# A change to a kernel

A Trainium2 kernel in raw Bass. Each change is traced through the code before it is run; then its result is given, and at the end why.

## The inputs

From the reference program:

~~~python
D_MODEL = 1024
BATCH = 1
SEQ = 1024
DEPTH = 1
DEC_BATCH = 8
DEC_SEQ = 8
PAST_LEN = 1024
PAGE_SIZE = 128
SB_HEADS = 8
SB_HEAD_DIM = 64
SB_WIDTH = SB_HEADS * SB_HEAD_DIM
SB_BLOCK = 128
SB_BIAS_INIT = -6.0
GLA_HEADS = 4
GLA_KEY_DIM = 64
GLA_VAL_DIM = 128
GLA_QK_WIDTH = GLA_HEADS * GLA_KEY_DIM
GLA_V_WIDTH = GLA_HEADS * GLA_VAL_DIM
GLA_GATE_RANK = 16
GLA_GATE_TEMP = 16.0
GLA_CHUNK = 16
MIX_WIDTH = SB_WIDTH + GLA_V_WIDTH
D_FF = 4 * D_MODEL
NORM_EPS = 1e-6
IN_SPLITS = (SB_WIDTH, SB_WIDTH, SB_WIDTH, GLA_QK_WIDTH, GLA_QK_WIDTH, GLA_V_WIDTH, GLA_V_WIDTH, GLA_GATE_RANK)
IN_WIDTH = 3 * SB_WIDTH + 2 * GLA_QK_WIDTH + 2 * GLA_V_WIDTH + GLA_GATE_RANK
kernel_name = "stickbreak_gla_hybrid_step"
_drawn_inputs = setup_inputs
def setup_inputs(seed: int = 0) -> dict:
    key = jax.random.key(seed)
    ks = jax.random.split(key, 24)
    n_pages = PAST_LEN // PAGE_SIZE
    n_used = DEC_BATCH * n_pages
    n_phys = n_used + max(1, n_used // 4)
    f32 = jnp.float32
    nrm = lambda k, s, sc: jax.random.normal(k, s, f32) * sc
    perm = jax.random.permutation(ks[7], n_phys)[:n_used].astype(jnp.int32)
    return {
        "x_prompt": nrm(ks[0], (BATCH, SEQ, D_MODEL), 1.0),
        "x_sample": nrm(ks[1], (DEC_BATCH, DEC_SEQ, D_MODEL), 1.0),
        "c_prompt": nrm(ks[2], (BATCH, D_MODEL), 1.0),
        "c_sample": nrm(ks[3], (DEC_BATCH, D_MODEL), 1.0),
        "cache_k": nrm(ks[4], (DEPTH, n_phys, PAGE_SIZE, SB_HEADS, SB_HEAD_DIM), 1.0),
        "cache_v": nrm(ks[5], (DEPTH, n_phys, PAGE_SIZE, SB_HEADS, SB_HEAD_DIM), 1.0),
        "state_gla": nrm(ks[6], (DEPTH, DEC_BATCH, GLA_HEADS, GLA_KEY_DIM, GLA_VAL_DIM), 0.3),
        "page_table": perm.reshape(DEC_BATCH, n_pages),
        "w_ada": nrm(ks[8], (DEPTH, D_MODEL, 6 * D_MODEL), 0.5 * D_MODEL ** -0.5),
        "b_ada": nrm(ks[9], (DEPTH, 6 * D_MODEL), 0.01),
        "g_mix": 1.0 + nrm(ks[10], (DEPTH, D_MODEL), 0.02),
        "w_in": nrm(ks[11], (DEPTH, D_MODEL, IN_WIDTH), D_MODEL ** -0.5),
        "b_sb": SB_BIAS_INIT + nrm(ks[20], (DEPTH, SB_HEADS), 0.5),
        "w_gla_gate": nrm(ks[12], (DEPTH, GLA_GATE_RANK, GLA_QK_WIDTH), GLA_GATE_RANK ** -0.5),
        "b_gla_gate": nrm(ks[13], (DEPTH, GLA_QK_WIDTH), 0.01),
        "g_gla_out": 1.0 + nrm(ks[14], (DEPTH, GLA_VAL_DIM), 0.02),
        "w_out": nrm(ks[15], (DEPTH, MIX_WIDTH, D_MODEL), MIX_WIDTH ** -0.5),
        "g_ffn": 1.0 + nrm(ks[16], (DEPTH, D_MODEL), 0.02),
        "w_up": nrm(ks[17], (DEPTH, D_MODEL, D_FF), D_MODEL ** -0.5),
        "w_down": nrm(ks[18], (DEPTH, D_FF, D_MODEL), D_FF ** -0.5),
        "g_final": 1.0 + nrm(ks[19], (D_MODEL,), 0.02),
    }
def setup_inputs(seed=0):
    import zlib
    import numpy as np
    out = dict(_drawn_inputs(seed))
    spreads = {}
    factors = {'cache_k': 3.261,
     'b_sb': 7.384,
     'b_gla_gate': 8.0,
     'g_gla_out': 26.539,
     'g_ffn': 6.151,
     'g_final': 7.956}
    for name, (base, spread) in spreads.items():
        noise = np.random.default_rng([zlib.crc32(name.encode()), seed]).standard_normal(out[name].shape)
        drawn = base * np.exp(spread * noise) if base else spread * noise
        out[name] = __import__('jax').numpy.asarray(drawn.astype(out[name].dtype))
    for name, factor in factors.items():
        out[name] = (out[name] * factor).astype(out[name].dtype)
    return out
~~~

## The kernel

This version passes the check below. Parts that the changes do not touch are left out, as marked.

~~~python
from contextlib import ExitStack, contextmanager
import concourse.bass as bass
from concourse import mybir
F32 = mybir.dt.float32
F32R = mybir.dt.float32r
BF16 = mybir.dt.bfloat16
ALU = mybir.AluOpType
ACT = mybir.ActivationFunctionType
P = 128
D = 1024
KD = D // P
TP = 1024
NSEQ, NEW = 8, 8
TS = NSEQ * NEW
T = TP + TS
NT = TP // P
PAGE = 128
NPAGE = 8
HEADS, HD = 8, 64
SB = HEADS * HD
GH, GK, GV = 4, 64, 128
# ... lines 22 to 28 left out
PANEL = 256
NMOD = 1 + NSEQ
CHUNKS = [(0, 384), (384, 384), (768, 320)]
SUB = 32
# ... lines 33 to 35 left out
ROW_KG = ROW_QG + GH * GK
ROW_VG = ROW_KG + GH * GK
ROW_RG = ROW_VG + GH * GV
ROW_A = ROW_RG + GH * GV
LAST = IN_W - P
VEC_B = 2 * KD + 3
# ... lines 42 to 48 stand in the diff
        self.offsets, self.names, self.kept = {}, {}, []
        self.psum = ctx.enter_context(nc.psum_tensor("psum", [P, 8, 512], F32))
        self.bank = [self.psum[:, i, :] for i in range(8)]
# ... lines 52 to 65 left out
    def sb(self, name, shape, dt=F32, ctx=None):
        made = (ctx or self.ctx).enter_context(self.nc.sbuf_tensor(name, shape, dt))
        size = 1
        for n in shape[1:]:
            size *= n
        self.offsets[name] = self.nc.sbuf_base - 4 * size
        self.names[id(made)] = name
        self.kept.append(made)
        return made
    def over(self, name, size, dt, tensor, at=0):
        offset = self.offsets[self.names[id(tensor)]] + 4 * at
        return self.nc.alloc_sbuf_tensor_at(name, [P, size], dt, offset=offset)[:]
    def at(self, name, rows, size, dt, offset):
        made = self.nc.alloc_sbuf_tensor_at(name, [rows, size], dt, offset=offset)[:]
        self.offsets[name] = offset
        return made
    def named(self, made, name):
        self.names[id(made)] = name
        self.kept.append(made)
        return made
    def sem(self, name):
        return self.nc.alloc_semaphore(name=name)
    @contextmanager
    def part(self):
        before = self.nc.snapshot_sems()
# ... lines 91 to 102 left out
class Panels:
    def __init__(self, g, ctx, tag, buffers=None, first=None, split=None):
        self.raw = buffers.raw if buffers else [first or g.sb(f"{tag}_raw0", [P, KD, PANEL], ctx=ctx), g.sb(f"{tag}_raw1", [P, KD, PANEL], ctx=ctx)]
# ... lines 106 to 113 stand in the diff
    def load(self, dma, src, cols, s):
        dma.dma_start(self.raw[s][:], src[:, cols].rearrange("(k p) c -> p k c", p=P)).then_inc(self.loaded[s], 16)
    def first_hi(self, act):
        act.wait_ge(self.loaded[0], 16)
        act.copy(self.hi[0][:], self.raw[0][:]).then_inc(self.hi_done, 1)
    def first_lo(self, pool):
        pool.wait_ge(self.hi_done, 1)
        pool.tensor_tensor(self.lo[0][:], self.raw[0][:], self.hi[0][:], ALU.subtract).then_inc(self.lo_done, 1)
def condition(pe, g, bank, w, k0, n, cols=slice(0, 512)):
    for k in range(k0, k0 + n):
        q = k % 4 * QUAD
        last = pe.matmul(bank[q:q + QUAD, cols], g.cT[:, k, :], w[:, k - k0, :], start=(k < 4), stop=(k >= 4),
                         skip_group_check=True)
# ... lines 127 to 129 left out
        last = pe.matmul(bank[:, c0 + m * NMOD:c0 + (m + 1) * NMOD], rows[:, m * P:(m + 1) * P], g.gather[:],
                         start=True, stop=True, skip_group_check=True)
# ... lines 132 to 140 left out
class FirstNorm:
# ... lines 142 to 150 left out
        self.s_x = [g.sem(f"n1_x{i}_loaded") for i in range(9)]
# ... lines 152 to 156 left out
        self.s_hi = g.sem("n1_hi")
# ... lines 158 to 160 left out
        self.s_lo = g.sem("n1_lo")
        self.order = [0, 1, 2, 3, 4, 5, 8, 6, 7]
    def buffers(self, banks, tmp, junk):
# ... lines 164 to 175 left out
        t0, tw = CHUNKS[c]
        return k, slice(t0, min(t0 + tw, TP)), min(tw, TP - t0)
    def at(self, i):
        return self.order.index(i) + 1
# ... lines 180 to 197 left out
    def turn(self, pe, u, first):
        c, k = self.UNITS[u]
        bank = self.bank(u)
        tiles = [8] if c == 3 else [t for t in range(3 * c, 3 * c + 3) if t < 8]
        pe.wait_ge(self.s_xn, max(self.at(t) for t in tiles))
        if u - len(self.banks) >= first:
            pe.wait_ge(self.s_lo, u - len(self.banks) + 1)
        if c == 3:
            for k in range(KD):
                last = pe.transpose(bank[:, k * TS:(k + 1) * TS], self.x[8][:, k * P:(k + 1) * P], self.g.ident[0:TS, 0:TS])
        else:
            for i, t in enumerate(tiles):
                last = pe.transpose(bank[:, i * P:(i + 1) * P], self.x[t][:, k * P:(k + 1) * P], self.g.ident[:])
        last.then_inc(self.s_tr, 1)
# ... lines 212 to 215 left out
        k, cols, w = self.span(u)
# ... lines 217 to 230 left out
        k, cols, w = self.span(u)
# ... lines 232 to 241 left out
    def samples(self, dve, u):
# ... lines 243 to 246 left out
        hi, lo = g.op_hi[:, :, TP:T], g.op_lo[:, :, TP:T]
# ... lines 248 to 256 left out
def stage_start(g, w_in, n1):
    nc, io = g.nc, g.io
    NCH = 2 * D // 512
    with ExitStack() as ctx:
        sb = lambda *a: g.sb(*a, ctx=ctx)
        cx = sb("ada_cx", [P, KD, NMOD])
        w = [sb(f"ada_w{i}", [P, KD, 512])[:] for i in range(2)] + [n1.late.rearrange("p (k c) -> p k c", k=KD)]
        both = sb("ada_rows", [P, 2, 512])
# ... lines 265 to 280 left out
        s_mm = g.sem("ada_chunk_summed")
# ... lines 282 to 284 left out
        with nc.Block() as block:
# ... lines 286 to 324 left out
            def _(act):
                at = 0
# ... lines 327 to 399 left out
def three_products(pe, out, w_hi, w_lo, x_hi, x_lo, k, nk):
    pe.matmul(out, w_hi, x_hi, start=(k == 0), stop=False)
    pe.matmul(out, w_hi, x_lo, start=False, stop=False)
    return pe.matmul(out, w_lo, x_hi, start=False, stop=(k == nk - 1))
def stage_project_in(g, w, hT_hi, hT_lo, n1, vst, ahead):
    nc, io = g.nc, g.io
# ... lines 406 to 409 left out
    N9 = NT + 1
# ... lines 411 to 416 left out
        return max(j for j, (q, _, _) in enumerate(groups) if q == p) + 1
# ... lines 418 to 425 left out
    with ExitStack() as ctx:
# ... lines 427 to 431 left out
        nx, bc = (free[:, i * 2 * T:(i + 1) * 2 * T].rearrange("p (m t) -> p m t", m=2) for i in range(2))
# ... lines 433 to 441 left out
        s_mm = g.sem("in_group_summed")
        s_ev = [g.sem("in_act_evacuated"), g.sem("in_dve_evacuated")]
        s_kt = g.sem("in_k_turned")
        s_kc = [g.sem("in_k_act_copied"), g.sem("in_k_dve_copied")]
        s_out = [g.sem(f"in_stage{i}_stored") for i in range(4)]
# ... lines 447 to 452 left out
        with nc.Block() as block:
# ... lines 454 to 510 left out
            def _(pe):
# ... lines 512 to 514 left out
                def turn(u):
                    f, b = turns[u]
                    if u >= 2:
                        pe.wait_ge(s_kc[u % 2], u // 2)
                    if b == 0:
                        evacuated(pe, feature_end(f))
                    for i in range(4 * b, min(4 * b + 4, N9)):
                        m = P if i < NT else TS
                        last = pe.transpose(g.bank[NB + u % 2][0:m, (i - 4 * b) * P:(i - 4 * b + 1) * P], stg[f % 4][:, i * P:i * P + m], g.ident[:])
                    last.then_inc(s_kt, 1)
# ... lines 525 to 623 left out
            def _(act):
# ... lines 625 to 631 left out
                def split(j):
# ... lines 633 to 665 left out
        sb = lambda *a: g.sb(*a, ctx=ctx)
# ... lines 667 to 673 left out
        self.loaded = [g.sem(f"pa_qk{i}_loaded") for i in range(2)]
# ... lines 675 to 679 left out
        self.s_c = g.sem("pa_constants")
    def streamed(self, ctx):
        g = self.g
        sb = lambda *a: g.sb(*a, ctx=ctx)
# ... lines 684 to 731 left out
class FirstSample:
    W_BYTES = 4 * KD * P
    def __init__(self, g):
        self.g = g
        self.offsets = {"k": g.offsets["in_raw0"], "hi": g.offsets["in_hi1"], "lo": g.offsets["in_lo1"],
                        "raw": RAW_AT, "table": RAW_AT + self.W_BYTES}
        shaped = lambda t: t.rearrange("p (k c) -> p k c", k=KD)
        self.k = shaped(g.at("sa_k0", P, NPAGE * SB, F32, self.offsets["k"]))
        self.hi = shaped(g.at("pg_hi0", P, KD * P, F32R, self.offsets["hi"]))
        self.lo = shaped(g.at("pg_lo0", P, KD * P, F32R, self.offsets["lo"]))
        self.raw = shaped(g.at("pg_raw0", P, KD * P, F32, self.offsets["raw"]))
# ... lines 743 to 746 left out
        self.s_hi = g.sem("pg_hi_done")
        self.s_lo = g.sem("pg_first_lo_done")
    def load(self, sp):
        io = self.g.io
# ... lines 751 to 758 left out
    def split_lo(self, pool):
        pool.wait_ge(self.s_hi, 1)
        pool.tensor_tensor(self.lo, self.raw, self.hi, ALU.subtract).then_inc(self.s_lo, 1)
class GatedAhead:
    def __init__(self, g):
        self.g = g
        at, size = GATED_AT, 2 * T
        shaped = []
# ... lines 767 to 769 left out
        self.k, self.q, self.bc = shaped
        self.s0 = g.at("gl_s0", P, NSEQ * GH * GV, F32, at).rearrange("p (s h v) -> p s h v", s=NSEQ, h=GH)
# ... lines 772 to 780 left out
    def zero(self, pool):
        pool.memset(self.s0, 0.0).then_inc(self.s_z, 1)
    def load(self, sp):
        g, io = self.g, self.g.io
        sp.dma_start(self.bc, g.logdecay).then_inc(self.s_bc, 16)
# ... lines 786 to 791 left out
        for h, rows in enumerate((slice(0, GK), slice(GK, P))):
            for m in range(2):
                sp.dma_start(self.s0[rows, :, 2 * m + h, :], states[h, m]).then_inc(self.s_s0, 16)
class FirstOut:
# ... lines 796 to 807 stand in the diff
    def split_lo(self, dve):
        dve.wait_ge(self.s_hi, 1)
        dve.tensor_tensor(self.lo, self.raw[:], self.hi, ALU.subtract).then_inc(self.s_lo, 1)
# ... lines 811 to 815 left out
def stage_project_gla_and_sample_attention(g, prompt, s_vl, ahead):
    nc, io = g.nc, g.io
# ... lines 818 to 821 left out
    with ExitStack() as ctx:
        sb = lambda *a: g.sb(*a, ctx=ctx)
        sb("sa_k0_room", [P, NPAGE, SB])
        raw1, kT = sb("pg_raw1", [P, KD, P]), sb("sa_kT", [P, 2, 4, P])
# ... lines 826 to 835 left out
        raw, whi, wlo = [ahead.raw, raw1], [ahead.hi, whi1], [ahead.lo, wlo1]
# ... lines 837 to 863 left out
        s_hi = ahead.s_hi
        s_lo = g.sem("pg_lo_done")
        s_mm = g.sem("pg_chunk_summed")
        s_ev = g.sem("pg_chunk_evacuated")
        s_st = [g.sem(f"pg_stage{i}_stored") for i in range(2)]
        s_c = g.sem("sa_constants")
        s_cd = g.sem("sa_dve_constants")
        s_kt = g.sem("sa_k_transposed")
# ... lines 872 to 878 left out
        s_x = g.sem("sa_sums_subtracted")
# ... lines 880 to 894 left out
        with nc.Block() as block:
# ... lines 896 to 958 left out
            def _(pe):
# ... lines 960 to 1059 left out
                for s in range(NSEQ):
                    if s > 0:
                        turn_weights(s - 1)
                    first = dense(s, [0])
                    if s == 0:
                        pieces(first, KD + 1)
                        first = dense(s, [1])
# ... lines 1067 to 1206 left out
def stage_prompt_attention(g, ops, gated):
# ... lines 1208 to 1215 left out
    HALF = slice(0, HD), slice(HD, P)
# ... lines 1217 to 1226 left out
    def first(u):
# ... lines 1228 to 1235 left out
        sb = lambda *a: g.sb(*a, ctx=ctx)
# ... lines 1237 to 1435 left out
def stage_gla(g, first_out, gated):
    nc, io = g.nc, g.io
    NSUB = P // SUB
    MID = SUB // 2 - 1
    QS = GK ** -0.5
    HALF = slice(0, GK), slice(GK, P)
    with ExitStack() as ctx:
        sb = lambda *a: g.sb(*a, ctx=ctx)
        first = first_out.raw
        k, q, bc, s0 = gated.k, gated.q, gated.bc, gated.s0
        st = sb("gl_state", [P, GH, GV])
# ... lines 1447 to 1457 left out
        fin = [fin2[:, i] for i in range(2)]
        ki = [sb(f"gl_ki{i}", [P, 2, NSUB, P]) for i in range(2)]
# ... lines 1460 to 1471 left out
        spare = sb("gl_sample_operands", [P, 2, 1024])
# ... lines 1473 to 1483 left out
        NADA = 4 * D // 512
# ... lines 1485 to 1492 left out
        s_c = g.sem("gl_constants")
# ... lines 1494 to 1497 left out
        s_D = g.sem("gl_ki_diff_by_vector")
        s_ki = g.sem("gl_ki_done")
        s_kt = g.sem("gl_kend_transposed")
# ... lines 1501 to 1504 left out
        s_sc = g.sem("gl_scored")
        s_cl = g.sem("gl_clamped")
        s_pt = g.sem("gl_masked")
        s_oo = g.sem("gl_o")
# ... lines 1509 to 1514 left out
        s_ot = g.sem("gl_on_transposed")
# ... lines 1516 to 1522 stand in the diff
        s_qd = g.sem("gl_qdec_done")
# ... lines 1524 to 1527 left out
        s_x = g.sem("gl_sample_dve")
# ... lines 1529 to 1531 left out
        N9 = NT + 1
        def tile(i):
            return slice(i * P, i * P + (P if i < NT else TS))
# ... lines 1535 to 1538 left out
        with nc.Block() as block:
            @block.sync
            def _(sp):
# ... lines 1542 to 1551 left out
                def weights(i):
                    at_least(sp, s_am, BEFORE[i] + 1)
                    if i in (10, 11):
                        sp.wait_ge(s_oo, 1)
                    sp.dma_start(wa[SLOT[i]], modulation_quarter(io, i)).then_inc(s_wa[SLOT[i]], 16)
                sp.dma_start(vs[:], g.vgnat[tile(NT)]).then_inc(s_vs, 16)
# ... lines 1558 to 1564 left out
                for n in range(N9):
# ... lines 1566 to 1568 left out
                    if n + 2 < NT:
                        load_v(n + 2)
                    if n < NADA - 2:
                        weights(4 * (n + 2) + 2)
                        weights(4 * (n + 2) + 3)
                    if 3 <= n + 2 < N9:
# ... lines 1575 to 1590 stand in the diff
                pool.memset(qi[0][:], 0.0).then_inc(s_z, 1)
                pool.memset(qi[1][:], 0.0).then_inc(s_z, 1)
                pool.memset(qs[:], 0.0).then_inc(s_z, 1)
                pool.memset(tri[:], 1.0).then_inc(s_c, 1)
                pool.memset(tri8[:], 1.0).then_inc(s_c, 1)
                pool.memset(rowm[:], 1.0).then_inc(s_c, 1)
                pool.memset(colm[:], 1.0).then_inc(s_c, 1)
                pool.wait_ge(s_c, 4)
                def keep(out, pattern, base, mult):
                    pool.affine_select(out=out, in_=out, compare_op=ALU.is_ge, fill=0.0, base=base,
                                       pattern=pattern, channel_multiplier=mult).then_inc(s_c, 1)
# ... lines 1602 to 1606 left out
                pool.wait_ge(s_c, 8)
# ... lines 1608 to 1610 left out
                def fin_lo(n):
                    cols = tile(nth(n))
# ... lines 1613 to 1619 stand in the diff
                def ada_rows(i):
                    act.wait_ge(s_am, 4 * i + 4)
                    at_least(act, s_at, i - 1)
                    act.copy(arow[i % 2][:], ADA[i]).then_inc(s_ar, 1)
                act.wait_ge(gated.s_bc, 16)
                act.activation(kinv, bc[:, :, TP:T], ACT.Exp, scale=GATE).then_inc(s_a, 1)
                act.activation(nx[:, :, TP:T], bc[:, :, TP:T], ACT.Exp, scale=-GATE).then_inc(s_a, 1)
# ... lines 1627 to 1632 left out
                act.activation(dec[:, :, NT:], bc[:, :, TP + NEW - 1:T:NEW], ACT.Exp, scale=-GATE).then_inc(s_a, 1)
# ... lines 1634 to 1683 left out
                def fin_hi(n):
                    act.wait_ge(s_fin, n + 1)
                    act.copy(g.op_hi[:, GH:2 * GH, tile(nth(n))], fin[n % 2][:, :, 0:size(n)]).then_inc(s_fh, 1)
                key_exps(0)
# ... lines 1688 to 1698 stand in the diff
                    normed(n)
                    if n + 1 < NT:
# ... lines 1701 to 1704 left out
                    if n == NT - 1:
                        act.wait_ge(s_qd, 3 * NT)
# ... lines 1707 to 1709 left out
            def _(dve):
# ... lines 1711 to 1715 left out
                def end_distances(n, w, t0):
                    b = bc[:, :, t0:t0 + n * w].rearrange("k m (n w) -> k m n w", w=w)
                    return dve.tensor_tensor(kend[:, :, t0:t0 + n * w].rearrange("k m (n w) -> k m n w", w=w), b,
                                             b[:, :, :, w - 1:w].to_broadcast([P, 2, n, w]), ALU.subtract)
                def middle_distances(m, t0, t1):
                    b = bc[:, m, t0:t1].rearrange("k (n w) -> k n w", w=SUB)
                    return dve.tensor_tensor(nx[:, m, t0:t1].rearrange("k (n w) -> k n w", w=SUB), b,
                                             b[:, :, MID:MID + 1].to_broadcast([P, (t1 - t0) // SUB, SUB]), ALU.subtract)
                pre(end_distances(NSEQ, NEW, TP))
# ... lines 1725 to 1730 stand in the diff
                    dve.wait_ge(s_at, i + 1)
                    add_bias(dve, g, ADA[i], 0, 2 * KD + 4 * i, 4).then_inc(s_ae, 1)
# ... lines 1733 to 1741 left out
                dve.scalar_tensor_tensor(out=nx[:, :, TP:T], in0=nx[:, :, TP:T], scalar=QS, in1=q[:, :, TP:T],
                                         op0=ALU.mult, op1=ALU.mult).then_inc(s_x, 1)
                def masked_queries():
                    dve.wait_ge(s_x, 1)
                    dve.wait_ge(s_c, 11)
                    for m in range(2):
                        pre(dve.tensor_tensor(qm[:, m], nx[:, m, TP:T].rearrange("k (o t) -> k o t", o=1).to_broadcast([P, NSEQ, TS]),
                                              colm, ALU.mult))
                def rest_distances():
                    end_distances(NT - 1, P, P).then_inc(s_rd, 1)
                    for m in range(2):
                        middle_distances(m, P, TP).then_inc(s_rd, 1)
# ... lines 1754 to 1767 stand in the diff
                        dve.scalar_tensor_tensor(out=ki[i % 2][:, m], in0=ki[i % 2][:, m], scalar=BIG,
                                                 in1=k[:, m:m + 1, tile(i)].to_broadcast([P, NSUB, P]),
                                                 op0=ALU.min, op1=ALU.mult).then_inc(s_ki, 1)
                    if i >= 2:
                        dve.wait_ge(s_oo, i)
# ... lines 1773 to 1777 left out
                    dve.scalar_tensor_tensor(out=qdec[i % 2][:], in0=eb[i % 2][:], scalar=QS, in1=q[:, :, tile(i)],
                                             op0=ALU.mult, op1=ALU.mult).then_inc(s_qd, 1)
                    for h in range(2):
                        dve.scalar_tensor_tensor(out=qi[i % 2][HALF[h], :, h, :], in0=nx[HALF[h], :, tile(i)], scalar=QS,
                                                 in1=q[HALF[h], :, tile(i)], op0=ALU.mult, op1=ALU.mult).then_inc(s_qd, 1)
                def scores(i):
                    rows = size(i)
                    s = SC[i % 2][0:rows].rearrange("k (h t) -> k h t", h=GH)[:, :, 0:rows]
                    p = pt[i % 2][0:rows, :, 0:rows]
                    dve.wait_ge(s_sc, i + 1)
                    if i >= 2:
                        dve.wait_ge(s_oo, i - 1)
                    dve.tensor_scalar(p, s, BIG, -BIG, ALU.min, ALU.max).then_inc(s_cl, 1)
                    dve.wait_ge(s_cl, i + 1)
                    mask = (tri[:] if i else tri8).rearrange("k (o t) -> k o t", o=1).to_broadcast([rows, GH, rows])
                    dve.tensor_tensor(p, p, mask, ALU.mult).then_inc(s_pt, 1)
                def gate_exponent(i):
                    w = size(i)
                    x = sr[i % 2][:, :, 0:w]
                    dve.wait_ge(s_se, 4 * i + 3)
                    dve.scalar_tensor_tensor(out=x, in0=rg[i % 3][:, :, 0:w], scalar=0.0, in1=x, op0=ALU.min,
                                             op1=ALU.subtract).then_inc(s_sd, 1)
# ... lines 1800 to 1803 left out
                def gated_output(i):
                    w = size(i)
                    dve.wait_ge(s_ot, i + 1)
                    if i >= 2:
                        dve.wait_ge(s_fl, i - 1)
# ... lines 1809 to 1826 left out
                def sample_state(q_):
                    dve.wait_ge(s_xp, q_ + 1)
                    for h in range(GH):
                        r = HALF[h % 2]
# ... lines 1831 to 1838 stand in the diff
                        ada_mod(n)
                    if n == NADA - 1:
# ... lines 1841 to 1846 stand in the diff
                        rest_distances()
                    if n > 0:
# ... lines 1849 to 1858 left out
                    if 1 <= n <= NSEQ:
# ... lines 1860 to 1871 stand in the diff
                    rows = size(n)
# ... lines 1873 to 1876 left out
                    if n > 2:
                        pe.wait_ge(s_x, 1 + 4 * (n - 2))
                    for m in range(2):
                        last = pe.transpose(KT[0:rows, m * P:(m + 1) * P], kend[:, m, tile(nth(n))], g.ident[:])
                    last.then_inc(s_kt, 1)
                def score(n):
                    at_least(pe, s_pt, n - 1)
                    if n > 0:
                        i = nth(n)
                        pe.wait_ge(s_qd, 3 * i + 3)
# ... lines 1887 to 1944 left out
                def ada(i, quarters):
                    for m in quarters:
                        t = 4 * i + m
                        if t < 8:
                            pe.wait_ge(gated.s_w, 8 * 16)
                        else:
                            pe.wait_ge(s_wa[SLOT[t]], 16 * SLOT[:t + 1].count(SLOT[t]))
                        condition(pe, g, ADA[i], wa[SLOT[t]], m % 2 * 4, 4, slice(m // 2 * 256, (m // 2 + 1) * 256)).then_inc(s_am, 1)
# ... lines 1953 to 1955 left out
                def sample_outer(q_):
                    pe.wait_ge(s_km, q_ + 1)
                    pe.wait_ge(s_x, 1 + 4 * q_)
                    pe.wait_ge(s_kn, min(q_ + 3, N9))
                    for m in range(2):
                        for h in range(2):
                            head, c0 = 2 * m + h, m * GV
                            last = pe.matmul(XP[HALF[h], c0:c0 + GV], kem[q_ % 2][:, head * GK:(head + 1) * GK],
# ... lines 1964 to 1975 stand in the diff
                    if 0 < n < NADA - 1:
                        pe.wait_ge(s_ae, n + 1)
                        ada(n + 1, (0, 1))
# ... lines 1979 to 1984 left out
                    if 0 < n < NT:
                        turn_keys(n + 1)
                        score(n + 1)
                    if n + 1 < NADA:
# ... lines 1989 to 1995 stand in the diff
        self.g = g
# ... lines 1997 to 2000 left out
        self.s_hi = g.sem("n2_hi")
# ... lines 2002 to 2005 left out
    def buffers(self, xn, mod):
# ... lines 2007 to 2009 left out
        t0, tw = CHUNKS[c]
        return k, slice(t0, min(t0 + tw, TP)), min(tw, TP - t0)
    def rstd(self, act, c, bank):
        t0, tw = CHUNKS[c]
        act.activation(self.rb[:, t0:t0 + tw], bank[:, 0:tw], ACT.Ln, scale=1.0 / D, bias=self.g.eps[:]).then_inc(self.s_ln, 1)
# ... lines 2015 to 2018 left out
        k, cols, w = self.piece(j)
# ... lines 2020 to 2032 left out
        k, cols, w = self.piece(j)
# ... lines 2034 to 2043 left out
        k, cols, w = self.piece(j)
# ... lines 2045 to 2047 left out
    def low_pool(self, pool, j):
        g = self.g
        k, cols, w = self.piece(j)
        pool.wait_ge(self.s_md, j // 2 + 1)
        pool.tensor_tensor(g.op_lo[:, k, cols], self.mod[j // 2 % 2][:, 0:w], g.op_hi[:, k, cols], ALU.subtract).then_inc(self.s_lop, 1)
    def samples(self, dve, xsn):
# ... lines 2054 to 2056 left out
        hi, lo = g.op_hi[:, :, TP:T], g.op_lo[:, :, TP:T]
# ... lines 2058 to 2065 left out
        dve.tensor_copy(hi, xsn).then_inc(self.s_sn, 1)
        dve.wait_ge(self.s_sn, 4)
        dve.tensor_tensor(lo, xsn, hi, ALU.subtract).then_inc(self.s_sn, 1)
    def wait_chunk(self, pe, c):
        pe.wait_ge(self.s_lop, 4 * c + 4)
# ... lines 2071 to 2077 stand in the diff
    xs = io["x_sample"].rearrange("s t d -> (s t) d")
    NC = len(CHUNKS)
# ... lines 2080 to 2096 stand in the diff
        s_ss = g.sem("out_squares_summed")
        groups = [(c, k) for c in range(NC) for k in range(KD)]
# ... lines 2099 to 2101 left out
        with nc.Block() as block:
            @block.sync
            def _(sp):
# ... lines 2105 to 2115 stand in the diff
                    panel(l)
                for p in range(2):
                    sp.wait_ge(w.lo_done, NL - 1 + p)
                    w_mlp.load(sp, io["w_up"][0], slice(p * PANEL, (p + 1) * PANEL), p)
            @block.gpsimd
            def _(pool):
# ... lines 2122 to 2131 stand in the diff
                            n2.low_pool(pool, piece)
                    if j % 2 and j // 2 + 2 < NL:
                        lo(j // 2 + 2)
                w_mlp.first_lo(pool)
            @block.scalar
            def _(act):
                def round_hi(l):
                    act.wait_ge(w.loaded[l % 2], 16 * (l // 2 + 1))
                    if l >= 2:
                        act.wait_ge(s_mm, 2 * (l - 1))
                    act.copy(w.hi[l % 2][:], w.raw[l % 2][:]).then_inc(w.hi_done, 1)
                def copy_turn(j):
                    c, k = groups[j]
                    t0, tw = CHUNKS[c]
# ... lines 2146 to 2152 stand in the diff
                    t0, tw = CHUNKS[c]
                    if j % 2 and j // 2 + 2 < NL:
                        round_hi(j // 2 + 2)
                    if j == NG - 3:
                        act.wait_ge(s_mm, NG - 2)
                        w_mlp.first_hi(act)
# ... lines 2159 to 2164 stand in the diff
                    if j > KD and k == 1:
                        act.wait_ge(s_ss, j - 1)
                        n2.rstd(act, c - 1, g.bank[4 + c])
                    for piece in normed_at(j):
                        n2.high(act, piece)
                act.wait_ge(s_ss, NG)
# ... lines 2171 to 2180 stand in the diff
                        t = tmp[kc % 2]
                        dve.tensor_tensor(by_seq(t[:]), by_seq(b[:, pw:tw]), seq_row(g.modT[:, GA1 * KD + kc, 1:NMOD]), ALU.mult).then_inc(s_tm, 1)
# ... lines 2183 to 2193 left out
            def _(pe):
                def turn(j):
                    c, k = groups[j]
                    b = g.bank[3 + j % 2]
                    if j >= 2:
                        pe.wait_ge(s_xc, j - 1)
                    for i in range(3):
                        m = P if 3 * c + i < NT else TS
                        if k == 0:
                            pe.wait_ge(s_x[3 * c + i], 16)
                        last = pe.transpose(b[:, i * P:i * P + m], x[3 * c + i][0:m, k * P:(k + 1) * P], g.ident[0:m, 0:m])
                    last.then_inc(s_xt, 1)
                def sum_squares(j):
                    c, k = groups[j]
                    tw = CHUNKS[c][1]
                    pe.wait_ge(s_sq, j + 1)
                    pe.matmul(g.bank[5 + c][:, 0:tw], ones[:], sq[j % 2][:, 0:tw], start=(k == 0), stop=(k == KD - 1)).then_inc(s_ss, 1)
                for j, (c, kc) in enumerate(groups):
                    l, m = divmod(j, 2)
                    t0, tw = CHUNKS[c]
                    if m == 0:
# ... lines 2215 to 2229 stand in the diff
                        sum_squares(j - 1)
                sum_squares(NG - 1)
# ... lines 2232 to 2245 left out
def stage_mlp_and_final(g, w, h_hi, h_lo, n2):
    nc, io = g.nc, g.io
# ... lines 2248 to 2257 left out
    LAST = NI
    NH = HALF_T
    NQ = QUARTER_T
    with ExitStack() as ctx:
# ... lines 2262 to 2289 left out
        S_HI = [t[:].rearrange("p k c -> p (k c)") for t in w.hi]
        S_LO = [t[:].rearrange("p k c -> p (k c)") for t in w.lo]
        S_RAW = [g.over(f"mlp_s_raw{i}", W4, F32, w.lo[i]) for i in range(2)]
        s_mm = g.sem("mlp_group_summed")
# ... lines 2294 to 2312 left out
        N9 = NT + 1
# ... lines 2314 to 2327 left out
        s_out = [g.sem(f"fin_y{i}_stored") for i in range(3)]
# ... lines 2329 to 2373 left out
        def split_lo(eng, i, done):
            eng.wait_ge(s_shi, i + 1)
            hi, lo = s_view(S_HI[i % 2], i), s_view(S_LO[i % 2], i)
            single = i == LAST or len(product(i)[1]) == 1
            src = weights_of(i) if single else s_view(S_RAW[i % 2], i)
            eng.tensor_tensor(lo, src, hi.bitcast(F32), ALU.subtract).then_inc(done, 1)
        with nc.Block() as block:
# ... lines 2381 to 2670 left out
            def _(pe):
                def products(out, w_hi, w_lo, x_hi, x_lo, start, stop):
                    pe.matmul(out, w_hi, x_hi, start=start, stop=False, skip_group_check=True)
                    pe.matmul(out, w_hi, x_lo, start=False, stop=False, skip_group_check=True)
                    return pe.matmul(out, w_lo, x_hi, start=False, stop=stop, skip_group_check=True)
# ... lines 2676 to 2687 left out
                for i in range(NI):
# ... lines 2689 to 2691 left out
                    hi, lo = quad(S_HI[i % 2]), quad(S_LO[i % 2])
# ... lines 2693 to 2705 left out
                def turn(t):
                    n = fin_rows(t)
                    if t in (2, 3, 4, 5, 6, 7):
                        pe.wait_ge(s_y, 2 * (t - 2) + 2)
                    for half in range(2):
                        for k in range(4):
                            last = pe.transpose(fin_bank(t, half)[0:n, k * P:(k + 1) * P], g.x1T[:, half * 4 + k, t * P:t * P + n], g.ident[:])
                        last.then_inc(s_tr, 1)
                pe.wait_ge(s_slp, lows(LAST, False))
                pe.wait_ge(s_tlo, NI + 1)
                hi, lo = (t.rearrange("p (k c) -> p k c", k=2) for t in (S_HI[LAST % 2], S_LO[LAST % 2]))
# ... lines 2717 to 2736 left out
def build(nc, io):
    with ExitStack() as ctx:
        g = Program(nc, io, ctx)
        g.op_hi = g.sb("op_hi", [P, KD, T], F32R)
        g.op_lo = g.sb("op_lo", [P, KD, T], F32R)
# ... lines 2742 to 2756 left out
        raw = g.sb("out_raw0", [P, KD, PANEL])
        first = FirstOut(g, raw)
        s_states = stage_gla(g, first, gated)
# ... lines 2760 to 2769 stand in the diff
        ("state_prompt", (1, 1, GH, GK, GV)),
        ("k_sample", (1, NSEQ, NEW, HEADS, HD)), ("v_sample", (1, NSEQ, NEW, HEADS, HD)),
        ("state_sample", (1, NSEQ, GH, GK, GV))]
INS = ["x_prompt", "x_sample", "c_prompt", "c_sample", "cache_k", "cache_v", "state_gla", "page_table", "w_ada", "b_ada",
       "g_mix", "w_in", "b_sb", "w_gla_gate", "b_gla_gate", "g_gla_out", "w_out", "g_ffn", "w_up", "w_down", "g_final"]
# ... lines 2775 to 2779 left out
    arrays, io = {}, {}
# ... lines 2781 to 2783 left out
        io[name] = nc.dram_tensor(f"in_{name}", a.shape, mybir.dt.from_np(a.dtype), kind="ExternalInput").ap()
    for name, shape in OUTS:
        io[name] = nc.dram_tensor(name, shape, F32, kind="ExternalOutput").ap()
    build(nc, io)
    r = run_bass_kernel_spmd(nc, [arrays], core_ids=[0])
    return tuple(r.results[0][name] for name, _ in OUTS)
~~~

## The check

Each version is built for the chip and then run in the instruction-level simulator with its race detector on. The run must end, and the outputs must be finite and agree with the reference within bounds. A version can fail by a data race, a semaphore race, a deadlock, NaN or inf, wrong values, a read of memory that it has not written, or a refusal by the build. The simulator fills memory that was never written with NaN and refuses most reads of bytes that still belong to an earlier tile.

## Change 1, to the kernel above

~~~diff
--- before.py
+++ after.py
@@ -42,7 +42,9 @@
 SH1, SC1, GA1, SH2, SC2, GA2 = range(6)
 RAW_AT = 224992
 GATED_AT = 186848
-OUT_HI_AT, OUT_LO_AT = 143104, 159488
+OUT_RAW1_AT, OUT_HI_AT, OUT_LO_AT, OUT_X_AT = 134912, 143104, 159488, 180224
+X_BUFFER = [2, 3, 4, 5, 6, 7, 0, 1, 8]
+X_AHEAD = 5
 class Program:
     def __init__(self, nc, io, ctx):
         self.nc, self.io, self.ctx = nc, io, ctx
@@ -106,8 +108,8 @@
         self.hi = buffers.hi if buffers else [g.sb(f"{tag}_hi{i}", [P, KD, PANEL], F32R, ctx=ctx) for i in range(2)]
         self.lo = buffers.lo if buffers else [g.sb(f"{tag}_lo{i}", [P, KD, PANEL], F32R, ctx=ctx) for i in range(2)]
         if split:
-            assert split.offsets == (g.offsets[f"{tag}_hi0"], g.offsets[f"{tag}_lo0"])
-            self.hi[0], self.lo[0] = split.hi, split.lo
+            assert split.offsets == tuple(g.offsets[f"{tag}_{t}"] for t in ("raw1", "hi0", "lo0"))
+            self.raw[1], self.hi[0], self.lo[0] = split.raw1, split.hi, split.lo
         self.loaded = [g.sem(f"{tag}_raw{i}_loaded") for i in range(2)]
         self.hi_done = g.sem(f"{tag}_hi_done")
         self.lo_done = g.sem(f"{tag}_lo_done")
@@ -796,12 +798,31 @@
     def __init__(self, g, raw):
         shaped = lambda t: t.rearrange("p (k c) -> p k c", k=KD)
         self.raw = raw
-        self.offsets = OUT_HI_AT, OUT_LO_AT
+        self.g = g
+        self.offsets = OUT_RAW1_AT, OUT_HI_AT, OUT_LO_AT
+        self.raw1 = g.named(shaped(g.at("out_second_raw", P, KD * PANEL, F32, OUT_RAW1_AT)), "out_second_raw")
+        self.x = [g.at(f"out_x_ahead{t}", P, D, F32, OUT_X_AT + 4 * D * X_BUFFER[t]) for t in range(X_AHEAD)]
         self.hi = g.named(shaped(g.at("out_first_hi", P, KD * PANEL, F32R, OUT_HI_AT)), "out_first_hi")
         self.lo = g.named(shaped(g.at("out_first_lo", P, KD * PANEL, F32R, OUT_LO_AT)), "out_first_lo")
         self.s_loaded = g.sem("out_first_loaded")
+        self.s_second = g.sem("out_second_loaded")
+        self.s_x = [g.sem(f"out_x_ahead{t}_loaded") for t in range(X_AHEAD)]
+        self.s_mm = g.sem("out_group_summed")
         self.s_hi = g.sem("out_panels_rounded")
         self.s_lo = g.sem("out_panels_low_done")
+    def load_x(self, sp):
+        for t in range(X_AHEAD):
+            sp.dma_start(self.x[t], self.g.io["x_prompt"][0][t * P:(t + 1) * P]).then_inc(self.s_x[t], 16)
+    def load_second(self, sp):
+        sp.dma_start(self.raw1, self.g.io["w_out"][0][:, PANEL:2 * PANEL].rearrange("(k p) c -> p k c", p=P)).then_inc(self.s_second, 16)
+    def products(self, pe, j, ks):
+        t0, tw = CHUNKS[0]
+        cols = slice(j * P, (j + 1) * P)
+        for k in ks:
+            last = three_products(pe, self.g.bank[j + 1][:, 0:tw], self.hi[:, k, cols], self.lo[:, k, cols],
+                                  self.g.op_hi[:, k, t0:t0 + tw], self.g.op_lo[:, k, t0:t0 + tw], k, KD)
+        if ks[-1] == KD - 1:
+            last.then_inc(self.s_mm, 1)
     def split_hi(self, act):
         act.wait_ge(self.s_loaded, 16)
         act.copy(self.hi, self.raw[:]).then_inc(self.s_hi, 1)
@@ -1516,7 +1537,8 @@
         s_fin = g.sem("gl_fin_done")
         s_fh = g.sem("gl_fin_hi")
         s_fl = g.sem("gl_fin_lo")
-        s_out = g.sem("gl_stored")
+        s_out = [g.sem("gl_prompt_state_stored"), g.sem("gl_sample_states_stored")]
+        s_f8 = g.sem("gl_last_fin_lo")
         s_v = [g.sem(f"gl_v{i}_loaded") for i in range(3)]
         s_vs = g.sem("gl_v_sample_loaded")
         s_eb = g.sem("gl_exp_bc")
@@ -1575,16 +1597,20 @@
                         load_r(n + 2)
                 sp.wait_ge(s_am, 4 * NADA)
                 sp.dma_start(first[:], io["w_out"][0][:, 0:PANEL].rearrange("(k p) c -> p k c", p=P)).then_inc(first_out.s_loaded, 16)
+                sp.wait_ge(s_qd, 3 * NT)
+                first_out.load_x(sp)
+                sp.wait_ge(s_pt, N9)
+                first_out.load_second(sp)
                 sp.wait_ge(s_st, 4 * NT)
                 outp = io["state_prompt"][0, 0].rearrange("(m h) k v -> h m k v", h=2)
                 for h in range(2):
                     for m in range(2):
-                        sp.dma_start(outp[h, m], st[HALF[h], 2 * m + h, :]).then_inc(s_out, 16)
+                        sp.dma_start(outp[h, m], st[HALF[h], 2 * m + h, :]).then_inc(s_out[0], 16)
                 sp.wait_ge(s_x, 1 + 4 * NSEQ)
                 outs = io["state_sample"][0].rearrange("s (m h) k v -> h m k s v", h=2)
                 for h in range(2):
                     for m in range(2):
-                        sp.dma_start(outs[h, m], s0[HALF[h], :, 2 * m + h, :]).then_inc(s_out, 16)
+                        sp.dma_start(outs[h, m], s0[HALF[h], :, 2 * m + h, :]).then_inc(s_out[1], 16)
             @block.gpsimd
             def _(pool):
                 pool.memset(st[:], 0.0).then_inc(s_z, 1)
@@ -1613,7 +1639,7 @@
                     pool.wait_ge(s_fh, n + 1)
                     pool.tensor_tensor(g.op_lo[:, GH:2 * GH, cols], fin[n % 2][:, :, 0:size(n)],
                                        g.op_hi[:, GH:2 * GH, cols], ALU.subtract).then_inc(s_fl, 1)
-                for n in range(N9):
+                for n in range(N9 - 1):
                     fin_lo(n)
             @block.scalar
             def _(act):
@@ -1688,11 +1714,13 @@
                 ada_rows(0)
                 copy_kn(0)
                 for n in range(N9):
+                    if n == 0:
+                        ada_rows(1)
                     gate_ln(n)
                     if n == 0:
                         rest_exps()
                     norms(n)
-                    if n + 1 < NADA:
+                    if 0 < n < NADA - 1:
                         ada_rows(n + 1)
                     if n + 1 < N9:
                         copy_kn(n + 1)
@@ -1725,6 +1753,15 @@
                 pre(end_distances(1, P, 0))
                 for m in range(2):
                     pre(middle_distances(m, 0, P))
+                def key_distances(i):
+                    b = bc[:, :, tile(i)]
+                    mid = b.rearrange("k m (n w) -> k m n w", w=SUB)[:, :, :, MID:MID + 1]
+                    if i >= 2:
+                        dve.wait_ge(s_sc, i)
+                    for m in range(2):
+                        dve.tensor_tensor(ki[i % 2][:, m], b[:, m:m + 1, :].to_broadcast([P, NSUB, P]),
+                                          mid[:, m].to_broadcast([P, NSUB, P]), ALU.subtract).then_inc(s_D, 1)
+                key_distances(0)
                 dve.wait_ge(gated.s_q, 16)
                 dve.wait_ge(gated.s_k, 16)
                 def ada_mod(i):
@@ -1754,14 +1791,6 @@
                 def rest_kend():
                     dve.wait_ge(s_re, 1)
                     dve.tensor_tensor(kend[:, :, P:TP], kend[:, :, P:TP], k[:, :, P:TP], ALU.mult).then_inc(s_rk, 1)
-                def key_distances(i):
-                    b = bc[:, :, tile(i)]
-                    mid = b.rearrange("k m (n w) -> k m n w", w=SUB)[:, :, :, MID:MID + 1]
-                    if i >= 2:
-                        dve.wait_ge(s_sc, i)
-                    for m in range(2):
-                        dve.tensor_tensor(ki[i % 2][:, m], b[:, m:m + 1, :].to_broadcast([P, NSUB, P]),
-                                          mid[:, m].to_broadcast([P, NSUB, P]), ALU.subtract).then_inc(s_D, 1)
                 def keys(i):
                     for m in range(2):
                         dve.wait_ge(s_E, 2 * i + m + 1)
@@ -1831,8 +1860,6 @@
                         c0 = h // 2 * GV
                         dve.scalar_tensor_tensor(out=s0[r, q_, h, :], in0=s0[r, q_, h, :], scalar=dec[r, h // 2, NT + q_:NT + q_ + 1],
                                                  in1=XP[r, c0:c0 + GV], op0=ALU.mult, op1=ALU.add).then_inc(s_x, 1)
-                key_distances(0)
-                masked_queries()
                 scores(0)
                 for n in range(N9 + 1):
                     if 0 < n < NADA:
@@ -1841,6 +1868,8 @@
                         scale_gain(dve, g, g.mul2, SC2, KD)
                     if n < NT:
                         keys(n)
+                    if n == 0:
+                        masked_queries()
                     if n + 1 < NT:
                         key_distances(n + 1)
                     if n == 0:
@@ -1860,12 +1889,14 @@
                         mask_keys(n - 1)
                     if n > 0:
                         gated_output(n - 1)
-                    if n == NT:
-                        dve.wait_ge(s_kt, N9)
-                        dve.wait_ge(s_oo, N9)
-                        first_out.split_lo(dve)
                     if n + 1 < N9:
                         scores(n + 1)
+                    if n == NT - 1:
+                        dve.wait_ge(s_kt, N9)
+                        first_out.split_lo(dve)
+                dve.wait_ge(s_fh, N9)
+                dve.tensor_tensor(g.op_lo[:, GH:2 * GH, tile(NT - 1)], fin[NT % 2], g.op_hi[:, GH:2 * GH, tile(NT - 1)],
+                                  ALU.subtract).then_inc(s_f8, 1)
             @block.tensor
             def _(pe):
                 def turn_keys(n):
@@ -1964,12 +1995,13 @@
                                              vs[:, head * GV:(head + 1) * GV], start=True, stop=True, skip_group_check=True)
                     last.then_inc(s_xp, 1)
                 ada(0, range(4))
-                ada(1, range(4))
                 pe.wait_ge(s_d, 9)
                 turn_keys(0)
                 score(0)
+                ada(1, (0, 1))
                 turn_ada(0)
                 turn_keys(1)
+                ada(1, (2, 3))
                 score(1)
                 for n in range(N9):
                     output(n)
@@ -1989,7 +2021,12 @@
                         turn_ada(n + 1)
                     if n > 0:
                         sample_outer(n - 1)
+                pe.wait_ge(first_out.s_lo, 1)
+                pe.wait_ge(s_fl, 4)
+                first_out.products(pe, 0, range(0, 4))
                 turn_out(NT)
+                first_out.products(pe, 0, range(4, KD))
+                first_out.products(pe, 1, range(0, 4))
     return s_out
 class SecondNorm:
     def __init__(self, g, ctx):
@@ -2071,7 +2108,7 @@
         pe.wait_ge(self.s_lod, 4 * c + 4)
         if c == 2:
             pe.wait_ge(self.s_sn, 5)
-def stage_project_out_and_norm(g, w, w_mlp, n2, s_states):
+def stage_project_out_and_norm(g, w, w_mlp, n2, s_states, first):
     nc, io = g.nc, g.io
     w_out = io["w_out"][0]
     xp = io["x_prompt"][0]
@@ -2080,17 +2117,19 @@
     NP = D // PANEL
     NL = NC * NP
     with ExitStack() as ctx:
-        x = [g.sb(f"out_x{i}", [P, D], ctx=ctx) for i in range(9)]
+        buffers = [g.sb(f"out_x{i}", [P, D], ctx=ctx) for i in range(9)]
+        assert g.offsets["out_x0"] == OUT_X_AT
+        x = first.x + [buffers[X_BUFFER[i]][:] for i in range(X_AHEAD, 9)]
         tmp = [g.sb(f"out_tmp{i}", [P, TS], ctx=ctx) for i in range(2)]
         sq = [g.sb(f"out_sq{i}", [P, CHUNKS[0][1]], ctx=ctx) for i in range(2)]
         ones = g.sb("out_ones", [P, P], ctx=ctx)
         halves = [x[i][:, h * 512:h * 512 + 384] for i in range(3) for h in range(2)]
         n2.buffers(halves[0:4], halves[4:6])
-        s_x = [g.sem(f"out_x{i}_loaded") for i in range(9)]
+        s_x = first.s_x + [g.sem(f"out_x{i}_loaded") for i in range(X_AHEAD, 9)]
         s_c = g.sem("out_ones_set")
         s_xt = g.sem("out_x_transposed")
         s_xc = g.sem("out_x_copied")
-        s_mm = g.sem("out_group_summed")
+        s_mm = first.s_mm
         s_ev = g.sem("out_added")
         s_tm = g.sem("out_sample_scaled")
         s_sq = g.sem("out_squared")
@@ -2105,11 +2144,10 @@
                 def panel(l):
                     p = l % NP
                     sp.dma_start(w.raw[l % 2][:], w_out[:, p * PANEL:(p + 1) * PANEL].rearrange("(k p) c -> p k c", p=P)).then_inc(w.loaded[l % 2], 16)
-                panel(1)
-                for i in range(8):
-                    if i == 7:
-                        sp.wait_ge(s_states, 8 * 16)
-                    sp.dma_start(x[i][:], xp[i * P:(i + 1) * P]).then_inc(s_x[i], 16)
+                for i in (6, 7, 5):
+                    if i == 5:
+                        sp.wait_ge(s_states[1], 4 * 16)
+                    sp.dma_start(x[i], xp[i * P:(i + 1) * P]).then_inc(s_x[i], 16)
                 sp.dma_start(x[8][0:TS], xs).then_inc(s_x[8], 16)
                 for l in range(2, NL):
                     sp.wait_ge(w.lo_done, l - 1)
@@ -2122,10 +2160,9 @@
                 def lo(l):
                     pool.wait_ge(w.hi_done, l + 1)
                     pool.tensor_tensor(w.lo[l % 2][:], w.raw[l % 2][:], w.hi[l % 2][:], ALU.subtract).then_inc(w.lo_done, 1)
-                pool.wait_ge(s_states, 8 * 16)
+                pool.wait_ge(s_states[1], 4 * 16)
                 pool.memset(ones[:], 1.0).then_inc(s_c, 1)
-                pool.wait_ge(w.lo_done, 1)
-                lo(1)
+                pool.wait_ge(w.lo_done, 2)
                 for j in range(NG):
                     for piece in normed_at(j):
                         if piece % 2 == 0:
@@ -2146,7 +2183,7 @@
                     act.wait_ge(s_xt, j + 1)
                     act.copy(g.x1T[:, k, t0:t0 + tw], g.bank[3 + j % 2][:, 0:tw]).then_inc(s_xc, 1)
                 round_hi(1)
-                act.wait_ge(s_states, 8 * 16)
+                act.wait_ge(s_states[0], 4 * 16)
                 for j in range(2):
                     copy_turn(j)
                 for j, (c, k) in enumerate(groups):
@@ -2159,6 +2196,8 @@
                     act.wait_ge(s_ev, j + 1)
                     if j >= 2:
                         act.wait_ge(s_ss, j - 1)
+                    if j == 0:
+                        act.wait_ge(s_states[1], 4 * 16)
                     act.activation(sq[j % 2][:, 0:tw], g.x1T[:, k, t0:t0 + tw], ACT.Square).then_inc(s_sq, 1)
                     if j + 2 < NG:
                         copy_turn(j + 2)
@@ -2171,10 +2210,12 @@
                 n2.rstd(act, NC - 1, g.bank[4 + NC])
             @block.vector
             def _(dve):
+                dve.wait_ge(w.hi_done, 2)
+                dve.tensor_tensor(w.lo[1][:], w.raw[1], w.hi[1][:], ALU.subtract).then_inc(w.lo_done, 1)
                 for j, (c, kc) in enumerate(groups):
                     t0, tw = CHUNKS[c]
                     pw = min(tw, TP - t0)
-                    b = g.bank[j % 3]
+                    b = g.bank[(j + 1) % 3]
                     dve.wait_ge(s_mm, j + 1)
                     dve.wait_ge(s_xc, j + 1)
                     if c == 2:
@@ -2215,15 +2256,22 @@
                         pe.wait_ge(w.lo_done, l + 1)
                     if j >= 3:
                         pe.wait_ge(s_ev, j - 2)
-                    for k in range(KD):
-                        cols = slice(m * P, (m + 1) * P)
-                        last = three_products(pe, g.bank[j % 3][:, 0:tw], w.hi[l % 2][:, k, cols], w.lo[l % 2][:, k, cols],
-                                              g.op_hi[:, k, t0:t0 + tw], g.op_lo[:, k, t0:t0 + tw], k, KD)
-                    last.then_inc(s_mm, 1)
                     if j == 0:
                         turn(0)
                         turn(1)
                         pe.wait_ge(s_c, 1)
+                        turn(2)
+                        continue
+                    if j == 1:
+                        first.products(pe, 1, range(4, KD))
+                        turn(3)
+                        sum_squares(0)
+                        continue
+                    for k in range(KD):
+                        cols = slice(m * P, (m + 1) * P)
+                        last = three_products(pe, g.bank[(j + 1) % 3][:, 0:tw], w.hi[l % 2][:, k, cols], w.lo[l % 2][:, k, cols],
+                                              g.op_hi[:, k, t0:t0 + tw], g.op_lo[:, k, t0:t0 + tw], k, KD)
+                    last.then_inc(s_mm, 1)
                     if j + 2 < NG:
                         turn(j + 2)
                     if j >= 1:
@@ -2760,10 +2808,10 @@
         g.x1T = g.sb("x1T", [P, KD, T])
         with ExitStack() as c:
             w_out = Panels(g, c, "out", first=raw, split=first)
-            w_out.loaded[0], w_out.hi_done, w_out.lo_done = first.s_loaded, first.s_hi, first.s_lo
+            w_out.loaded, w_out.hi_done, w_out.lo_done = [first.s_loaded, first.s_second], first.s_hi, first.s_lo
             w_mlp = Panels(g, c, "mlp", w_out)
             n2 = SecondNorm(g, c)
-            stage_project_out_and_norm(g, w_out, w_mlp, n2, s_states)
+            stage_project_out_and_norm(g, w_out, w_mlp, n2, s_states, first)
             stage_mlp_and_final(g, w_mlp, g.op_hi, g.op_lo, n2)
 OUTS = [("y_prompt", (1, TP, D)), ("y_sample", (NSEQ, NEW, D)),
         ("k_prompt", (1, 1, TP, HEADS, HD)), ("v_prompt", (1, 1, TP, HEADS, HD)),
~~~

### Trace

1. The diff, hunk by hunk.
- Constants: `OUT_RAW1_AT`, `OUT_X_AT`, `X_BUFFER`, `X_AHEAD`.
- `Panels`: the split also supplies `raw[1]`.
- `FirstOut`: `raw1`, five x tiles, `s_second`, `s_x`, `s_mm`, `load_x`, `load_second`, `products` (banks 1 and 2).
- `stage_gla` semaphores: `s_out` becomes a pair; `s_f8` is new.
- sync: early loads of x and of the second panel; state stores counted apart.
- gpsimd: `fin_lo` for 8 trips instead of 9.
- scalar: `ada_rows(1)` before `gate_ln(0)`.
- vector: `key_distances(0)` earlier, `masked_queries()` later, `split_lo` at n = 7 without the `s_oo` wait, last low part on this engine.
- tensor: `ada(1)` split in two; products at the tail.
- Output stage: x order, waits on the two state counts, `lo(1)` on vector, banks `(j + 1) % 3`, groups 0 and 1 partly precomputed.
- `build`: shared semaphores and an argument.

2. Addresses. A panel takes 8*256*4 = 8192 bytes. raw1 is 134912 to 143104, hi0 143104 to 151296, hi1 to 159488, lo0 to 167680, lo1 to 175872. `rb` of 1088*4 = 4352 bytes would reach 180224, which is `OUT_X_AT`. The asserts agree with this. x1T takes 34816 bytes, so it would run from 100096 to 134912. The peak is unchanged, since the nine x buffers already existed.

3. Do the early x tiles land on live data? Tiles 0 to 4 use buffers 2 to 6, bytes 188416 to 208896. `GATED_AT` = 186848 starts three arrays of 8704 bytes (k, q, bc, if allocated in name order), ending at 212960; s0 takes 16384 bytes to 229344. So the tiles cover most of k, all of q and part of bc, not s0. The guard is `sp.wait_ge(s_qd, 3 * NT)` = 24. Counts come three per tile from `keys`-side code, i = 0 to 7. Tile 7's final `s_qd` increment follows the vector reads of k, q and bc on that FIFO. Scalar reads of bc for `eb` precede `qdec`, which reads `eb`. The scalar's other printed bc reads belong to the early sample exponents. Nothing printed reads the range later.

4. Remaining x tiles. The order is (6, 7, 5), then 8. Tile 6 is buffer 0 (180224), tile 7 buffer 1 (184320 to 188416), both below s0. Tile 5 is buffer 7, 208896 to 212992, reaching 32 bytes into s0. The line `sp.wait_ge(s_states[1], 4 * 16)` precedes it, and tile 8 (buffer 8, wholly in s0) follows on the same issuing queue. The s0 stores total 4*16 = 64. Closed.

5. The other state waits. `gl_state` begins the stage's allocation after raw0, so it lies under x1T; scalar waits `s_states[0]` for 64 before the first `copy_turn`. tmp, sq and ones lie from 217088 up, inside s0. Pool waits `s_states[1]` before ones; scalar waits it before the first sq. Vector writes tmp only at c == 2, after `s_xc` counts for copies issued behind scalar's j = 0 wait. Ordered.

6. Does splitting `ada(1)` deadlock? Scalar now waits `s_am` for 8 before `gate_ln(0)`. Tensor reaches quarters 2 and 3 through `s_d` 9, `turn_keys(0)`, `score(0)`, quarters 0 and 1, `turn_ada(0)` and `turn_keys(1)`. `turn_ada(0)` needs `ada_rows(0)`, and `turn_keys(1)` presumably needs `copy_kn(0)`; both are before scalar's loop. Keys for tile 0 use `kend` of tile 0, made before `rest_exps`. The waits inside `turn_keys` are partly left out. Rows 2 to 7 still come from n = 1 to 6, so all 8 are copied once.

7. Does `masked_queries` moving behind `scores(0)` starve `pe.wait_ge(s_d, 9)`? Its `pre` calls seem to feed `s_d`. If 9 included the two masks, `scores(0)` would wait `s_sc` 1 from a tensor engine waiting on masks behind `scores(0)`: a cycle. Four `pre` calls are printed earlier (two end distances, two middle distances). The left-out lines before the sample query would have to supply five: two `kend` products, the sample key and two query halves fit that number. The count itself is unseen, so this stays a small open risk. In `output(0)`, masks come after `keys(0)`, whose `s_qd` 3 `score(1)` already needs, so no later cycle appears.

8. `key_distances(0)` earlier: it reads bc, which vector already read in `end_distances`, and writes ki[0], which no earlier printed tile used. The definition precedes the call. `s_D` receives the same two increments.

9. `split_lo` at n = 7. It waits `s_kt` 9, from `turn_keys(8)` in tensor trip 7. `scores(8)` just before already waited `s_sc` 9, issued behind `turn_keys(8)`, so the wait adds no block. `s_hi` comes from scalar's branch at trip 7, behind `s_qd` 24, already counted. Whether `normed(7)` needs vector trip 8 is in left-out lines. The dropped `s_oo` 9 matters only if bytes 159488 to 167680 hold something `output(8)` reads. `s_kt` points to `kend` there. The old split ran before `gated_output(8)`, and `sample_outer(7)` was unguarded by it, so their operands lie elsewhere. The stage's layout is left out; nothing printed shows a collision.

10. Second panel: raw1 waits `s_pt` 9, hence all scores and their operands are finished. `round_hi(1)` waits `loaded[1]`, now `s_second`, for 16. Panel 3 later waits 32. Consistent.

11. Last low part. Sample is n = 0 (`tri8`) and tile t is n = t + 1, so n = 8 is tile 7, buffer fin[0], matching `fin[NT % 2]`. Vector waits `s_fh` 9. Pool gives `s_fl` 8; `gated_output(8)` asks 7. PE's `s_fl` 4 covers the sample and tiles 0, 1, 2: columns 0 to 384 exactly.

12. Tail products. They wait `s_lo` 1, which implies hi. Group 0 accumulates k 0 to 3, then 4 to 7 around `turn_out(NT)`; group 1 does k 0 to 3 and continues in the next stage with start false. The Trainium skill's PSUM page says another `first_mm` in the same bank would clear the bits. The next stage writes banks 3, 4 and 3 (`turn(0)`, `turn(1)`, `turn(2)`) and bank 5 only after group 1 closes. Bank 2 stays whole. The stage's own bank assignment for `turn_out` and the last readers is left out; choosing 1 and 2 by shifting away from 0 fits a free pair.

13. Output stage trips. j = 0: tensor turns 0, 1, 2; `turn(2)` waits `s_xc` 1, given by `copy_turn(0)`. Vector uses bank 1 at `s_mm` 1. j = 1: closes group 1, `s_mm` 2, turn 3 (`s_xc` 2), squares 0. j = 2: bank 0; j = 3: bank 1 after `s_ev` 1. j = 23: bank 0 after `s_ev` 21, where group 20 used bank 0. Counts agree.

14. `lo_done`: 1 from the split, 2 from vector's new subtract after `hi_done` 2. Pool waits 2 and then does `lo(2)` at j = 1, after `hi_done` 3, whose rounding waited `s_mm` 2. Only one producer is possible per count. raw[1] is an access pattern, so the bare `w.raw[1]` is legal, and `named` registers it for `over`.

15. No printed line gives a fault. The riskiest access is the write of lo at n = 7 without the output wait, closed as far as printed by `dve.wait_ge(s_kt, N9)`; next are the tail writes to banks 1 and 2 while the stage's last readers run. If it fails, a race at those bytes or banks is likelier than the `s_d` cycle of step 7. The forecast is a pass.

Verdict before the run: it passes the check (chance of passing: 71 in 100).

### Result

The version failed with a data race.

~~~text
RaceCondition: Single-core race (core 0)
READ(gl_sample_operands) without proper synchronization with prior op WRITE(gl_sample_operands) which is Pool instruction #144, but this READ is only synchronized with Pool instructions through #135.
Prior Instruction I-9180 :  PL TensorScalarAffineSelect wait:S[gl_constants]>=8 out=[dt.float32@gl_sample_operands_set+1920:[[2048, 64], [1, 64]]] in=[R[Pool_zero], dt.float32@gl_sample_operands_set+1920:[[2048, 64], [1, 64]]] base=0 pattern=[[-8, 8], [0, 8]] channel_multiplier=1 compare_op=AluOpType.is_ge fill_value=nan  update:S[gl_constants]++1
Current Instruction I-9563 : DVE TensorTensor wait:S[gl_clamped]>=1 out=[dt.float32@gl_pt_set:[[1024, 64], [128, 4], [1, 64]]] in=[dt.float32@gl_pt_set:[[1024, 64], [128, 4], [1, 64]], dt.float32@gl_sample_operands_set+1920:[[2048, 64], [0, 4], [1, 64]]] op=AluOpType.mult  update:S[gl_masked]++1
~~~

## Trying a fix

Vector's `TensorTensor` reads `gl_sample_operands` at +1920 under a `gl_clamped` wait of 1. That is the mask multiply of `scores(0)`, which takes `tri8`. Pool #144, an `affine_select` waiting `gl_constants` for 8, writes those bytes; Vector is ordered only through Pool #135. `scores` itself never waits on `s_c`. Before the change, `masked_queries()` stood just before `scores(0)`, and its `dve.wait_ge(s_c, 11)` covered this read too. The change moved that call behind `keys(0)` and took the wait along. The repair puts the same count before the first mask read while the mask products stay late. One wait in front of `scores(0)` also orders `tri` for later tiles. `colm` keeps its own wait, and every printed `mask_keys` call comes later.

~~~diff
--- before.py
+++ after.py
@@ -1861,4 +1861,5 @@
                         dve.scalar_tensor_tensor(out=s0[r, q_, h, :], in0=s0[r, q_, h, :], scalar=dec[r, h // 2, NT + q_:NT + q_ + 1],
                                                  in1=XP[r, c0:c0 + GV], op0=ALU.mult, op1=ALU.add).then_inc(s_x, 1)
+                dve.wait_ge(s_c, 11)
                 scores(0)
                 for n in range(N9 + 1):
~~~

The count 11 stood at this very place in the passing kernel, so it is reachable there and covers Pool #144. Only the wait returns; the mask products stay behind `keys(0)`, so the tensor engine's `s_d` order is as changed. No byte or increment is added. The risk is a second fault that this one hid: the early low panel without its `s_oo` wait, or the tail products in banks 1 and 2. Chance of passing: 77 in 100.

The patched version passed the check.

The pass confirms that the missing wait was the only fault the check found; the patched version was not run on a chip. The patch cures the fault, because the mask read now follows the writes. It orders slightly more than the fault needs: the clamp of `scores(0)` reads no mask, yet it waits too. Inside `scores`, between the clamp and the mask multiply, the same wait would leave the clamp free.

## Why change 1 failed

The rule is in the Trainium skill's architecture overview: the engines run in parallel and synchronize only through semaphores. `s_sc` comes from the tensor engine and `s_cl` from vector itself. The message shows that whatever order they carry reaches only Pool #135, so neither orders the mask read behind Pool #144. Before the change, program order on vector's queue put the wait ahead of the read. A chip lacks this order too; stale mask values could reach the scores. Whether timing would expose it there is not run.

The trace in hindsight. Step 7 went wrong. It examined this very move, but asked only about cycles of waits, at `pe.wait_ge(s_d, 9)` and in `output(0)`. It never listed what left with the block: the wait on `s_c` stands in the printed body, ahead of the `colm` multiplies. `scores` is printed too, and its waits are on `s_sc`, `s_cl` and, from i = 2, `s_oo`. With Pool's printed `memset` of `tri8`, which counts on `s_c`, those lines sufficed to raise the question. Vector's left-out lines could have held another wait on `s_c`; the message shows that none covers this read.

Step 15's "No printed line gives a fault" and its forecast of a pass are false. It ranked the lo write and the tail banks as riskiest; the run stopped elsewhere, and the patched version passes with both unchanged. The `s_d` cycle that step 7 left open does not occur either: the patched version ends its run with that count untouched.

Step 9's "already counted" holds: in trip 7 `scores(8)` waits for `s_sc` 9, and the tensor engine's `score(8)` first waits for `s_qd` 24.

To carry over. When a block that contains a wait moves later on its engine's queue, list every later instruction that relied on that wait, and check that each one that now runs ahead of the block is still ordered behind the producer, for example by a wait ahead of it on that queue or by a chain of waits through another engine.
